# A change to a kernel

A Trainium2 kernel in raw Bass. Each change is traced through the code before it is run; then its result is given, and at the end why.

## The inputs

From the reference program:

~~~python
D_MODEL = 1024
BATCH = 1
SEQ = 2048
DEPTH = 1
D_MIX = D_MODEL
HG_HEADS = 4
HG_DK = 64
HG_DV = 64
HG_WIDTH = HG_HEADS * HG_DV
HG_CHUNK = 64
POOL_WINDOWS = (2, 4, 8, 16)
POOL_GROUPS = len(POOL_WINDOWS)
POOL_GDIM = 64
POOL_WIDTH = POOL_GROUPS * POOL_GDIM
ATT_HEADS = 8
ATT_KV_HEADS = 2
ATT_HDIM = 64
ATT_WIDTH = ATT_HEADS * ATT_HDIM
WINDOW = 128
ATT_BLOCK = WINDOW
D_FF = 2816
CONV_WIDTH = 3
EPS = 1e-6
IN_COLS = (HG_HEADS * HG_DK, HG_HEADS * HG_DK, HG_WIDTH, HG_WIDTH, POOL_WIDTH,
           ATT_WIDTH, ATT_KV_HEADS * ATT_HDIM, ATT_KV_HEADS * ATT_HDIM)
IN_SPLITS = tuple(int(s) for s in np.cumsum(IN_COLS)[:-1])
D_IN = sum(IN_COLS)
kernel_name = 'hymba_style_hybrid_block'
_drawn_inputs = setup_inputs
def setup_inputs(seed: int = 0) -> dict:
    key = jax.random.key(seed)
    ks = jax.random.split(key, 20)
    def nrm(k, shape, scale):
        return jax.random.normal(k, shape, jnp.float32) * scale
    return {
        'x': nrm(ks[0], (BATCH, SEQ, D_MODEL), 1.0),
        'c': nrm(ks[1], (BATCH, D_MODEL), 1.0),
        'w_ada': nrm(ks[2], (DEPTH, D_MODEL, 6 * D_MODEL), D_MODEL ** -0.5),
        'b_ada': nrm(ks[3], (DEPTH, 6 * D_MODEL), 0.01),
        'g_pre_mix': 1.0 + nrm(ks[4], (DEPTH, D_MODEL), 0.1),
        'g_post_mix': 1.0 + nrm(ks[5], (DEPTH, D_MODEL), 0.1),
        'w_in': nrm(ks[6], (DEPTH, D_MODEL, D_IN), D_MODEL ** -0.5),
        'hg_lb_logits': nrm(ks[7], (DEPTH, HG_HEADS * HG_DK), 1.0),
        'hg_norm': 1.0 + nrm(ks[8], (DEPTH, HG_DV), 0.1),
        'pool_w': nrm(ks[9], (DEPTH, POOL_GROUPS, POOL_GDIM, POOL_GDIM), POOL_GDIM ** -0.5),
        'pool_scale': 1.0 + nrm(ks[10], (DEPTH, POOL_WIDTH), 0.1),
        'attn_sinks': nrm(ks[11], (DEPTH, ATT_HEADS), 1.0),
        'w_out': nrm(ks[12], (DEPTH, D_MIX, D_MODEL), D_MIX ** -0.5),
        'g_pre_ffn': 1.0 + nrm(ks[13], (DEPTH, D_MODEL), 0.1),
        'g_post_ffn': 1.0 + nrm(ks[14], (DEPTH, D_MODEL), 0.1),
        'w_up': nrm(ks[15], (DEPTH, D_MODEL, 2 * D_FF), D_MODEL ** -0.5),
        'conv_w': nrm(ks[16], (DEPTH, CONV_WIDTH, 2 * D_FF), CONV_WIDTH ** -0.5),
        'conv_b': nrm(ks[17], (DEPTH, 2 * D_FF), 0.01),
        'w_down': nrm(ks[18], (DEPTH, D_FF, D_MODEL), D_FF ** -0.5),
    }
def setup_inputs(seed=0):
    import zlib
    import numpy as np
    out = dict(_drawn_inputs(seed))
    spreads = {}
    factors = {'b_ada': 3.644, 'attn_sinks': 8.0, 'conv_b': 8.0}
    for name, (base, spread) in spreads.items():
        noise = np.random.default_rng([zlib.crc32(name.encode()), seed]).standard_normal(out[name].shape)
        drawn = base * np.exp(spread * noise) if base else spread * noise
        out[name] = jnp.asarray(drawn.astype(out[name].dtype))
    for name, factor in factors.items():
        out[name] = (out[name] * factor).astype(out[name].dtype)
    return out
~~~

## The kernel

This version passes the check below. Parts that the changes do not touch are left out, as marked.

~~~python
import concourse.bass as bass
from concourse import mybir
from contextlib import ExitStack
P = 128
D = 1024
S = 2048
BT = 512
NB = S // BT
TT = BT // P
KD = D // P
DIN = 2048
FF = 2816
NFF = FF // P
FH = (8, 8, 6)
J0 = (0, 8, 16)
HH, HD = 4, 64
CH = 64
NC = BT // CH
AH, AD = 8, 64
WIN = 128
NEG = -3.0e38
EPS = 1e-6
LEVELS = (32, 16, 8, 4, 2, 1)
E_ = 16 + BT
UK = 8
RING = 4
IN_PAIRS = (2, 0, 4, 14, 10, 12, 8, 6)
U_IN, U_OUT = 16, 8
# ... lines 29 to 32 left out
UNITS = OFF_DN[2] + KD
OUT_K = ((2, 3), (0, 1), (4, 5), (6, 7))
DN_K = (((0, 1), (2, 3), (4, 5), (6, 7)),) * 2 + (((0, 1), (2,), (3, 4), (5,)),)
E_IN = U_IN
# ... lines 37 to 46 stand in the diff
        if off <= u < off + 8:
# ... lines 48 to 50 left out
class Steps:
    def __init__(self, eng, sem, base=0):
        self.eng, self.sem, self.base, self.n = eng, sem, base, 0
    def __call__(self, ins):
        self.n += 1
        ins.then_inc(self.sem, 1)
        self.eng.wait_ge(self.sem, self.base + self.n)
def hymba_block(nc, x, c, w_ada, b_ada, g_pre_mix, g_post_mix, w_in, hg_norm, pool_w, pool_scale,
# ... lines 59 to 64 left out
    ds = bass.ds
    x_d = x.rearrange("b s d -> (b s) d")
    out_d = out.rearrange("b s d -> (b s) d")
    w_ada_d = w_ada.rearrange("l (k p) n -> p (l k) n", p=P)
    w_in_d = w_in.rearrange("l (k p) n -> p (l k) n", p=P)
# ... lines 70 to 72 left out
    split_w = nc.dram_tensor("split_w", [UNITS, P, 2, UK * P], fp32, kind="Internal").ap()
    ctx = ExitStack()
    with ctx:
        def sb(name, shape, dt=fp32, at=ctx):
            return at.enter_context(nc.sbuf_tensor(name, shape, dt))
        def sem(name):
            return ctx.enter_context(nc.semaphore(name))
        hTh = sb("hTh", [P, KD, BT], f32r)
        hTl = sb("hTl", [P, KD, BT], f32r)
        wt = sb("wt", [P, RING, 2, UK, P], f32r)
        wh, wl = wt[:, :, 0, :, :], wt[:, :, 1, :, :]
        raw = sb("raw", [P, 2, UK, 256])
        res = ExitStack()
        XT = sb("XT", [P, TT, D], fp32, res)
# ... lines 87 to 91 left out
        T32 = sb("T32", [P, 2, BT])
        G = sb("G", [P, 2, D])
        ident = sb("ident", [P, P])
        ones = sb("ones", [P, P])
# ... lines 96 to 99 left out
        VT = sb("VT", [P, 90])
        CW = sb("CW", [P, 4, 2 * NFF])
        MOD = sb("MOD", [P, 48])
# ... lines 103 to 108 stand in the diff
        nsinks = sb("nsinks", [P, 2, 4])
        hn = sb("hn", [P, HD])
        PW = sb("PW", [P, 2, 2, P], f32r)
# ... lines 112 to 127 left out
        XN = sb("XN", [P, TT, D], fp32, nrm)
# ... lines 129 to 143 left out
        A = mb("A", [P, TT, HH, P])
# ... lines 145 to 148 left out
        AQ = mb("AQ", [P, AH // 2, BT])
# ... lines 150 to 152 left out
        ZB = sb("ZB", [P, 2, 2 * BT], fp32, early)
        ZR = sb("ZR", [P, 2, 2 * TT, P], fp32, early)
# ... lines 155 to 166 left out
        Y = fb("Y", [P, TT, D])
        ub = fb("ub", [P, 4, 2 + BT])
        cv = fb("cv", [P, 4, BT])
        P32 = fb("P32", [P, 2, BT])
        ffn.close()
        pre = ExitStack()
# ... lines 173 to 183 stand in the diff
          k_copied att_hi att_lo p_norm s_mm row_max probs es_ready p_tr p_copied pv_mm tile_done half_ready premul fin_r fin_done conv_done gelu_done
# ... lines 185 to 187 left out
        def split_place(u):
            chan, start, n = place(u)
            q = (u // 2) % 2
            if chan:
                return raw[:, q, :, start:start + n], wh[:, u % RING, :, :], wl[:, u % RING, :, :]
            return (raw[:, q, :, :].rearrange("p k n -> p (k n)")[:, start:start + n],
                    *(w[:, u % RING, :, :].rearrange("p k n -> p (k n)")[:, 0:n] for w in (wh, wl)))
        block = ctx.enter_context(nc.Block())
        @block.sync
# ... lines 197 to 230 stand in the diff
            def keep(u, row=None):
                n = 2 * UK * P if width(u) == UK * P else width(u)
                dst = split_w[u if row is None else row]
                src = wt[:, u % RING, :, :, :].rearrange("p a k n -> p a (k n)").bitcast(fp32)
                if n == 2 * UK * P:
                    sp.dma_start(dst, src).then_inc(s[f"kept{u % RING}"], 16)
                else:
                    sp.dma_start(dst[:, :, 0:n], src[:, :, 0:n]).then_inc(s[f"kept{u % RING}"], 16)
            def rows_of(u, i=None):
                src = split_w[u:u + 1] if i is None else split_w[ds(i * 4 + u, 1)]
# ... lines 241 to 258 left out
            def first_block():
# ... lines 260 to 263 left out
                def load_pair(q, src):
                    free_raw(q)
                    load(q % 2, src, KD)
                def load_half(q, w, k0, kt, n):
                    free_raw(q)
# ... lines 269 to 276 stand in the diff
                for f in range(3):
                    for i in range(FH[f] // 2):
                        for v in range(2):
                            col = i * 256 + J0[f] * P + v * FF
# ... lines 281 to 294 left out
            def later_block(b, last):
                ub_ = b * UNITS
                def refill(u):
                    sp.wait_ge(s["unit_done"], ub_ + (u - RING + 1))
                    fetch(u, n=width(u))
# ... lines 300 to 320 left out
            sp.wait_ge(s["out_stored"], 64 * (NB + 1))
        @block.gpsimd
        def _(pool):
            step = Steps(pool, s["pool_steps"])
            step(pool.memset(ones[:], 1.0))
# ... lines 326 to 331 stand in the diff
                n = P // (2 * w)
# ... lines 333 to 345 left out
            step(pool.affine_select(out=identb[:], in_=identb[:], compare_op=ALU.not_equal, fill=1.0, base=0,
# ... lines 347 to 353 stand in the diff
            for i, w in enumerate((2, 4, 8, 16)):
                sl = slice(64 * (i % 2), 64 * (i % 2) + 64)
# ... lines 356 to 363 left out
            step(pool.memset(PW[:].bitcast(fp32), 0.0))
            pool.memset(SS[:, 0, :, :], 0.0).then_inc(s["const_ready"], 1)
            def low(base, u):
# ... lines 367 to 379 stand in the diff
                def refill(base, u):
                    if first:
                        pool.wait_ge(s["unit_done"], base + (u - RING + 1))
                        low(base, u)
# ... lines 384 to 429 left out
            with pool.Fori(1, NB) as b:
                one_block(b, False)
        @block.tensor
        def _(pe):
            mm, tr = nc.tensor.matmul, nc.tensor.transpose
# ... lines 435 to 484 stand in the diff
                    if first:
                        pe.wait_ge(s["w_hi"], i * 4 + (u + 1))
                        pe.wait_ge(s["w_lo"], i * 4 + (u + 1))
                    else:
                        pe.wait_ge(s[f"pair{u % RING}"], (b - 1) * (16 * (UNITS // RING)) + i * 16 + 16 * (u // RING + 1))
# ... lines 490 to 496 left out
                def product_tm(u, n, ks, ph, hi, lo, first, last, bank_free=None):
# ... lines 498 to 509 left out
                    ins.then_inc(s["unit_done"], 1)
                def unit(u):
                    weights(u)
# ... lines 513 to 519 stand in the diff
                    return ins
                def token_major(xs, src, level=0):
                    if level:
                        pe.wait_ge(s["level_taken"], b * 13 + (2 * level + 1))
# ... lines 524 to 530 left out
                def level(o, tok):
# ... lines 532 to 539 left out
                    for t in range(TT):
                        for j in range(2):
                            if o:
                                col = (2 * (t % 2) + j) * P
                                ins = mm(ps[:, 4 + 2 * (o % 2) + t // 2, col:col + P],
                                         ZB[:, (o - 1) % 2, j * BT + t * P:j * BT + t * P + P],
                                         ZR[:, (o - 1) % 2, j * TT + t, :], start=True, stop=True)
                            else:
# ... lines 548 to 563 stand in the diff
                    unit(u)
                level(0, 2)
                pe.wait_ge(s["acc_taken"], eb_ + 8)
                token_major((2,), [lambda i: UT[:, 2, i * P:i * P + P]])
# ... lines 568 to 573 stand in the diff
                level(4, 3)
# ... lines 575 to 597 left out
                for n in range(NC):
                    r = slice(64 * (n % 2), 64 * (n % 2) + 64)
                    for h in range(HH):
                        col = (n // 2) * P + (h // 2) * 64
# ... lines 602 to 674 left out
                for a in range(2):
                    for t in range(TT):
                        ins = tr(ps[:, 4 + a, t * P:t * P + P], O[:, t, a * P:a * P + P], ident[:])
                    ins.then_inc(s["hgt_tr"], 1)
                pe.wait_ge(s["es_ready"], b * 8 + 8)
                out_unit(0)
# ... lines 681 to 687 stand in the diff
                        ins = transposed(k, k, (t,))
                        if t == TT - 1:
                            ins.then_inc(s["prep_tr"], 1)
# ... lines 691 to 696 left out
                for f in range(3):
                    with pe.Fori(0, FH[f] // 2) as i:
                        def bank(u):
# ... lines 700 to 744 left out
        def _(act):
            act.preload_act_table_set("natural_log_exp_and_others")
            def high(u):
                src, hi, _ = split_place(u)
                act.activation(hi, src, ACT.Copy).then_inc(s["w_hi"], 1)
            act.wait_ge(s["stage_taken"], 1)
            act.activation(cact[:], VT[:, 82:90], ACT.Exp, scale=-1.0).then_inc(s["act_ada"], 1)
            def next_square(t):
                act.activation(T32[:].rearrange("p a n -> p (a n)"), XN[:, t, :], ACT.Square,
                               accum_out=ss[:, 0, t:t + 1]).then_inc(s["next_sq"], 1)
            def next_inv_rms(count):
                act.wait_ge(s["next_sq"], count)
# ... lines 757 to 771 stand in the diff
                if k >= 2:
# ... lines 773 to 782 stand in the diff
                def refill(base, u, n=None):
                    if not first or (isinstance(u, int) and u >= UNITS):
                        return
                    act.wait_ge(s["unit_done"], base + (u - RING + 1))
# ... lines 787 to 792 stand in the diff
                    else:
                        off = (OFF_OUT,) + OFF_DN
                        act.wait_ge(s["unit_done"], ub_ + (off[ph] + 4 * n + 4))
# ... lines 796 to 808 left out
                def prep(z, k):
                    act.wait_ge(s["prep_tr"], b * 16 + (8 if z else 16) + k + 1)
                    bank = k if z else 4 + k % 4
                    to32((4 if z else 12) + k, ps[:, bank, :], AB[:, z, 0, k:k + 1], AB[:, z, 1, k:k + 1])
                def take(e, dst, src=None):
                    act.activation(dst, ps[:, e % 4, :] if src is None else src, ACT.Copy).then_inc(s["acc_taken"], 1)
                def done(u):
                    act.wait_ge(s["unit_done"], ub_ + (u + 1))
# ... lines 817 to 823 stand in the diff
                step(act.activation(T1[:], F[:], ACT.Abs))
                step(act.activation(T1[:], T1[:], ACT.Exp, scale=-1.0))
                act.activation(T1[:], T1[:], ACT.Ln, bias=ones[:, 0:1]).then_inc(s["softplus"], 1)
# ... lines 827 to 833 stand in the diff
                act.activation(QE[:], QE[:], ACT.Ln, bias=ones[:, 0:1]).then_inc(s["q_softplus"], 1)
# ... lines 835 to 837 left out
                act.activation(QE[:], QE[:], ACT.Exp).then_inc(s["q_exp"], 1)
# ... lines 839 to 845 stand in the diff
                act.wait_ge(s["kdd"], b + 1)
# ... lines 847 to 854 left out
                def token_tile(x_, dst):
                    act.wait_ge(s["tok_tr"], b * 7 + x_ + 1)
                    act.activation(dst, ps[:, 6 + x_ % 2, :], ACT.Copy).then_inc(s["tok_taken"], 1)
# ... lines 858 to 862 left out
                for kv in range(2):
# ... lines 864 to 895 stand in the diff
                pair_tile(5, KDT, 0)
# ... lines 897 to 952 left out
                    to32(2 + a, ps[:, 4 + a, :])
# ... lines 954 to 959 stand in the diff
                        ss[:, 1, t:t + 1] if n else oh[:, 0, t:t + 1])).then_inc(s["half_ready"], 1)
                act.wait_ge(s["t32_split"], tb + 4)
# ... lines 962 to 1045 left out
        def _(dve):
            V = nc.vector
            tt, ts, stt = V.tensor_tensor, V.tensor_scalar, V.scalar_tensor_tensor
            pre_ = Steps(dve, s["dve_up"])
# ... lines 1050 to 1099 stand in the diff
                    ins = ts(DG[:, 8 * z + n, :], ident[:], GC[:, z, n:n + 1], None, ALU.mult)
                    if n % 4 < 3:
# ... lines 1102 to 1126 stand in the diff
                    dve.wait_ge(s["prep_r"], b * TT + t + 1)
                    ts(XN[:, t, :], XT[:, t, :], rs[:, 2, t:t + 1], None, ALU.mult).then_inc(s["xn_ready"], 1)
                def split(q, k):
                    dve.wait_ge(s["t32_ready"], tb + (q + 1))
                    step(V.tensor_copy(hTh[:, k, :], T32[:, q % 2, :]))
                    tt(hTl[:, k, :], T32[:, q % 2, :], hTh[:, k, :].bitcast(fp32), ALU.subtract)\
                        .then_inc(s["t32_split"], 1)
# ... lines 1134 to 1216 left out
                for o in range(len(LEVELS) + 1):
# ... lines 1218 to 1220 left out
                    if o + 1 < len(LEVELS):
                        level_sub(o + 1)
# ... lines 1223 to 1228 stand in the diff
                    dve.wait_ge(s["dstate_mm"], b + 1)
                    for a in range(2):
                        ins = stt(SS[:, n + 1, a, :], SS[:, n, a, :], EB[:, a, n:n + 1],
# ... lines 1232 to 1248 left out
                for x_ in range(1, 8):
# ... lines 1250 to 1254 left out
                    if x_ == 4:
                        dve.wait_ge(s["o_squared"], b + 1)
                        V.tensor_reduce(oss[:, 0, :], T1o, axis=AX, op=ALU.add).then_inc(s["oss_ready"], 1)
                    if x_ == 6:
                        dve.wait_ge(s["or_ready"], b + 1)
# ... lines 1260 to 1265 stand in the diff
                step(V.tensor_copy(KT[:, :, 0:WIN], KT[:, :, BT:BT + WIN]))
                step(V.tensor_copy(VA[:, 0, :], VA[:, TT, :]))
                step(V.tensor_copy(bmask[:, 1, :, :], bmask[:, 0, :, :]))
# ... lines 1269 to 1291 left out
                for f in range(3):
                    with dve.Fori(0, FH[f] // 2) as i:
                        m = b * (2 * NFF) + i * 4 + 2 * J0[f]
                        jb = b * NFF + i * 2 + J0[f]
                        up = Steps(dve, s["dve_up"], (b * (NFF // 2) + i + J0[f] // 2) * UP_STEPS + n_pre)
                        def conv(u):
                            col = i * 2 + (J0[f] + (u % 2) + NFF * (u // 2))
# ... lines 1299 to 1333 left out
                    for n in range(2 if f else 0):
                        for t in range(TT):
# ... lines 1336 to 1341 left out
                            tt(y, y, ps[:, 4 * n + t, :], ALU.add).then_inc(s["y_added"], 1)
                for t in range(TT):
                    dve.wait_ge(s["fin_r"], b * 2 * TT + TT + t + 1)
# ... lines 1345 to 1350 stand in the diff
    import numpy as _np
# ... lines 1352 to 1364 left out
~~~

## The check

Each version is built for the chip and then run in the instruction-level simulator with its race detector on. The run must end, and the outputs must be finite and agree with the reference within bounds. A version can fail by a data race, a semaphore race, a deadlock, NaN or inf, wrong values, a read of memory that it has not written, or a refusal by the build. The simulator fills memory that was never written with NaN and refuses most reads of bytes that still belong to an earlier tile.

## Change 1, to the kernel above

~~~diff
--- before.py
+++ after.py
@@ -37,10 +37,14 @@
 E_DN0 = E_IN + U_UP[0]
 E_UP = (E_IN, E_DN0 + 2 * TT, E_DN0 + 2 * TT + U_UP[1])
 EVACS = E_UP[2] + U_UP[2]
-G_BANKS = (1, 2, 6, 7)
-ADA_SLOTS = 3
-ADA_LOADS = 6 * D // 512
-ADA_DVE = 6
+G_BANKS = (6, 7, 6, 7)
+ADA_SETS = 6 * D // 512
+ADA_PRE = 4
+ADA_AFTER = {0: 4, 1: 5, 2: 6, 4: 7, 5: 8, 6: 9, 8: 10, 9: 11}
+ADA_SLOT = ((0, 1), (2, 3), (4, 5), (6, 7), (0, 1), (2, 3), (8, 0), (1, 2), (3, 8), (0, 1), (8, 0), (1, 8))
+def ada_use(e, h):
+    slot = ADA_SLOT[e][h]
+    return slot, sum(s == slot for p in ADA_SLOT[:e] for s in p) + 1
 ACT_STEPS, DVE_STEPS, UP_STEPS, POOL_STEPS = 28, 91, 16, 21
 def place(u):
     for off, kts in ((OFF_OUT, OUT_K),) + tuple(zip(OFF_DN, DN_K)):
@@ -103,6 +107,8 @@
         AB = sb("AB", [P, 2, 2, KD])
         GC = sb("GC", [P, 2, KD])
         cact = sb("cact", [P, KD])
+        CA = sb("CA", [P, KD, 32])
+        sel = sb("sel", [P, 1])
         eps = sb("eps", [P, 1])
         sink = sb("sink", [P, AH])
         sinks = sb("sinks", [P, 2, 4])
@@ -173,11 +179,22 @@
         XN__ = sb("XN_place2", [P, TT, D], fp32, pre)
         stage = sb("stage", [P, 3, P], fp32, pre)
         PW32 = sb("PW32", [P, 2, 64], fp32, pre)
-        AW = sb("AW", [P, ADA_SLOTS, KD, 512], fp32, pre)
-        AA = sb("AA", [P, ADA_SLOTS, 512], fp32, pre)
+        sb("pre_rest_of_PV", [P, 544], fp32, pre)
+        AWQK = sb("AWQK", [P, 4, 512], fp32, pre)
+        sb("pre_B_A_VH", [P, 2 * BT + TT * HH * P + TT * 256], fp32, pre)
+        AWT = sb("AWT", [P, 4, 512], fp32, pre)
         pre.close()
+        gk = ExitStack()
+        AWG = sb("AWG", [P, 4, 512], fp32, gk)
+        gk.close()
+        quarter = lambda y: y.rearrange("p (k n) -> p k n", n=512)
+        AW = (quarter(XT[:, 0:2, :].rearrange("p t d -> p (t d)")), quarter(XT[:, 2:4, :].rearrange("p t d -> p (t d)")),
+              quarter(A[:].rearrange("p t h n -> p (t h n)")), AQ[:], quarter(ZB[:].rearrange("p a n -> p (a n)")),
+              quarter(ZR[:].rearrange("p a b n -> p (a b n)")), AWQK[:], AWT[:], AWG[:])
+        RB = lambda e: G[:, e % 4 // 2, (e % 2) * 512:(e % 2) * 512 + 512]
+        ada_bank = lambda e: e if e < ADA_PRE else 5
         ps = ctx.enter_context(nc.psum_tensor("ps", [P, 8, 512], fp32))
-        names = """ada0 ada1 ada2 ada_sum ada_steps ab_ready next_loaded next_sq next_r raw0 raw1 w_hi w_lo unit_done ada_mm params const_ready stage_tr stage_taken cact_ready mod_ready dg_ready
+        names = """ada0 ada1 ada2 ada3 ada4 ada5 ada6 ada7 ada8 ada_taken ada_col ident_ready params2 mod_read ab_ready next_loaded next_sq next_r raw0 raw1 w_hi w_lo unit_done ada_mm params const_ready stage_tr stage_taken cact_ready dg_ready
           g_mm g_taken x_loaded out_stored prep_r xn_ready prep_tr t32_ready t32_split acc_taken softplus logk k_ready qk_ready
           b_ready q_softplus q_sub q_exp q_ready bexp qe_ready kdd kdexp kd_ready lev_sub lev_exp z_ready level_mm level_taken
           tok_tr tok_taken dstate_mm state_ready pool_ready pool_mm hgo_mm hgo_taken oss_ready or_ready g_softplus g_sub g_exp o_squared o_gated o_ready hgt_tr
@@ -197,34 +214,39 @@
         def _(sp):
             def rows(dst, p0, src, n):
                 sp.dma_start(stage[p0:p0 + n, dst, :], src.rearrange("l (r q) -> (l r) q", q=P)).then_inc(s["params"], 16)
+            rows(0, 82, c, 8)
             rows(0, 0, b_ada, 48)
             rows(0, 48, g_pre_mix, 8)
             rows(0, 56, g_post_mix, 8)
             rows(0, 64, g_pre_ffn, 8)
             rows(0, 72, g_post_ffn, 8)
             rows(0, 80, pool_scale, 2)
-            rows(0, 82, c, 8)
-            sp.dma_start(stage[0:88, 1, :], conv_w[0, 0:2, :].rearrange("t (r q) -> (t r) q", q=P)).then_inc(s["params"], 16)
-            sp.dma_start(stage[0:44, 2, :], conv_w[0, 2:3, :].rearrange("t (r q) -> (t r) q", q=P)).then_inc(s["params"], 16)
-            rows(2, 44, conv_b, 44)
-            sp.dma_start(sink[:], attn_sinks.to_broadcast([P, AH])).then_inc(s["params"], 16)
-            sp.dma_start(hn[:], hg_norm.to_broadcast([P, HD])).then_inc(s["params"], 16)
+            def load(slot, src, kt):
+                sp.dma_start(raw[:, slot, 0:kt, :], src).then_inc(s[f"raw{slot}"], 16)
+            def load_ada(e, h):
+                slot, _ = ada_use(e, h)
+                sp.dma_start(AW[slot], w_ada_d[:, 4 * h:4 * h + 4, e * 512:e * 512 + 512]).then_inc(s[f"ada{slot}"], 16)
+            def load_set(e):
+                load_ada(e, 0)
+                load_ada(e, 1)
+            load_set(0)
+            sp.dma_start(XN[:], x_d[0:BT, :].rearrange("(t p) d -> p t d", p=P)).then_inc(s["next_loaded"], 16)
+            load_set(1)
+            for q in range(2):
+                load(q, w_in_d[:, :, IN_PAIRS[q] * P:IN_PAIRS[q] * P + 256], KD)
+            load_set(2)
+            load_set(3)
+            sp.dma_start(stage[0:88, 1, :], conv_w[0, 0:2, :].rearrange("t (r q) -> (t r) q", q=P)).then_inc(s["params2"], 16)
+            sp.dma_start(stage[0:44, 2, :], conv_w[0, 2:3, :].rearrange("t (r q) -> (t r) q", q=P)).then_inc(s["params2"], 16)
+            sp.dma_start(stage[44:88, 2, :], conv_b.rearrange("l (r q) -> (l r) q", q=P)).then_inc(s["params2"], 16)
+            sp.dma_start(sink[:], attn_sinks.to_broadcast([P, AH])).then_inc(s["params2"], 16)
+            sp.dma_start(hn[:], hg_norm.to_broadcast([P, HD])).then_inc(s["params2"], 16)
             for a in range(2):
                 sp.dma_start(PW32[64 * a:64 * a + 64, :, :],
-                             pool_w[0, a::2, :, :].rearrange("g c d -> c g d")).then_inc(s["params"], 16)
-            def load(slot, src, kt):
-                sp.dma_start(raw[:, slot, 0:kt, :], src).then_inc(s[f"raw{slot}"], 16)
-            for q in range(ADA_SLOTS):
-                sp.dma_start(AW[:, q, :, :], w_ada_d[:, :, q * 512:q * 512 + 512]).then_inc(s[f"ada{q}"], 16)
-                if q == 0:
-                    sp.dma_start(XN[:], x_d[0:BT, :].rearrange("(t p) d -> p t d", p=P)).then_inc(s["next_loaded"], 16)
-            for q in range(2):
-                load(q, w_in_d[:, :, IN_PAIRS[q] * P:IN_PAIRS[q] * P + 256], KD)
-            with sp.Fori(1, ADA_LOADS // ADA_SLOTS) as i:
-                for q in range(ADA_SLOTS):
-                    sp.wait_ge(s["ada_mm"], i * ADA_SLOTS + (q + 1))
-                    sp.dma_start(AW[:, q, :, :], w_ada_d[:, :, ds(i * (ADA_SLOTS * 512) + q * 512, 512)])\
-                      .then_inc(s[f"ada{q}"], 16)
+                             pool_w[0, a::2, :, :].rearrange("g c d -> c g d")).then_inc(s["params2"], 16)
+            for e in (4, 5):
+                sp.wait_ge(s["ada_mm"], e - 3)
+                load_set(e)
             sp.sem_inc(s["out_stored"], 64)
             def width(u):
                 return place(u)[2] if not place(u)[0] else UK * P
@@ -269,8 +291,28 @@
                     sp.dma_start(raw[:, q % 2, :, :].rearrange("p k n -> p (k n)")[:, 0:kt * 512]
                                  .rearrange("p (k n) -> p k n", n=512), w[:, k0:k0 + kt, n * 512:n * 512 + 512])\
                       .then_inc(s[f"raw{q % 2}"], 16)
-                for q in range(2, U_IN // 2):
+                def load_in(q):
                     load_pair(q, w_in_d[:, :, IN_PAIRS[q] * P:IN_PAIRS[q] * P + 256])
+                load_in(2)
+                load_in(3)
+                sp.wait_ge(s["prep_tr"], KD)
+                sp.wait_ge(s["ada_mm"], 5)
+                load_set(6)
+                sp.wait_ge(s["ada_mm"], 6)
+                load_set(7)
+                load_in(4)
+                sp.wait_ge(s["ada_mm"], 7)
+                load_set(8)
+                load_in(5)
+                sp.wait_ge(s["ada_mm"], 8)
+                load_set(9)
+                load_in(6)
+                sp.wait_ge(s["ada_mm"], 10)
+                load_set(10)
+                load_ada(11, 0)
+                load_in(7)
+                sp.wait_ge(s["ada_mm"], 11)
+                load_ada(11, 1)
                 for q in range(U_OUT // 2):
                     load_half(OFF_OUT // 2 + q, w_out_d, 4 * (q % 2), 4, q // 2)
                 load_x(0)
@@ -326,6 +368,10 @@
             step(pool.memset(ident[:], 0.0))
             step(pool.affine_select(out=ident[:], in_=ident[:], compare_op=ALU.not_equal, fill=1.0, base=0,
                                     pattern=[[-1, P]], channel_multiplier=1))
+            step(pool.memset(sel[:], 0.0))
+            for j in range(4):
+                step(pool.memset(sel[32 * j:32 * j + 1, :], 1.0))
+            pool.memset(eps[:], EPS).then_inc(s["ident_ready"], 1)
             step(pool.memset(hgmask[:], 0.0))
             for l, w in enumerate(LEVELS):
                 v = hgmask[:, l, :].rearrange("p (n w) -> p n w", w=w)
@@ -347,7 +393,6 @@
                                     pattern=[[-1, P]], channel_multiplier=1))
             step(pool.memset(cmask[:], 1.0))
             step(pool.memset(cmask[:].rearrange("p (n w) -> p n w", w=CH)[:, :, 0:1], 0.0))
-            step(pool.memset(eps[:], EPS))
             for par in range(2):
                 for q in range(2):
                     step(pool.memset(hsel[64 * par:64 * par + 64, q:q + 1], float(par == q)))
@@ -367,13 +412,6 @@
                 src, hi, lo = split_place(u)
                 pool.wait_ge(s["w_hi"], base + (u + 1))
                 pool.tensor_tensor(lo, src, hi.bitcast(fp32), ALU.subtract).then_inc(s["w_lo"], 1)
-            for u in range(RING):
-                low(0, u)
-            for k in range(KD):
-                pool.wait_ge(s["t32_ready"], k + 1)
-                step(pool.tensor_tensor(hTh[:, k, :], T32[:, k % 2, :], ones[:, 0:1].to_broadcast([P, BT]), ALU.mult))
-                pool.tensor_tensor(hTl[:, k, :], T32[:, k % 2, :], hTh[:, k, :].bitcast(fp32), ALU.subtract)\
-                    .then_inc(s["t32_split"], 1)
             n_pre = step.n
             def one_block(b, first):
                 ub_, eb_ = b * UNITS, b * EVACS
@@ -435,50 +473,49 @@
             def fenced(sem_, value):
                 pe.wait_ge(sem_, value)
                 pe.sem_inc(s["pe_fence"], 1)
-            pe.wait_ge(s["const_ready"], 1)
-            pe.wait_ge(s["params"], 16 * 14)
-            for i, n in enumerate((90, 88, 88)):
-                tr(ps[:, 1 + i, 0:n], stage[0:n, i, :], ident[0:n, 0:n]).then_inc(s["stage_tr"], 1)
-            def ada(i):
-                for q in range(ADA_SLOTS):
-                    pe.wait_ge(s[f"ada{q}"], i * 16 + 16)
-                    for h in range(4):
-                        col = ds(i * (4 * ADA_SLOTS) + (q * 4 + h + 64), 1)
-                        for k in range(ADA_DVE, KD):
-                            mm(ps[:, 0, col], AW[:, q, k, h * P:h * P + P], cact[:, k:k + 1],
-                               start=(k == ADA_DVE), stop=(k == KD - 1))
-                    pe.wait_ge(s["ada_sum"], i * ADA_SLOTS + (q + 1))
-                    for h in range(4):
-                        col = ds(i * (4 * ADA_SLOTS) + (q * 4 + h), 1)
-                        last = mm(ps[:, 0, col], AA[:, q, h * P:h * P + P], ones[:, 0:1], start=True, stop=True)
-                    last.then_inc(s["ada_mm"], 1)
-            pe.sem_inc(s["ada_mm"], ADA_SLOTS)
+            pe.wait_ge(s["ident_ready"], 1)
+            pe.wait_ge(s["params"], 16 * 7)
+            tr(ps[:, 1, 0:90], stage[0:90, 0, :], ident[0:90, 0:90]).then_inc(s["stage_tr"], 1)
+            def ada_rows(e):
+                for h in range(2):
+                    slot, use = ada_use(e, h)
+                    pe.wait_ge(s[f"ada{slot}"], 16 * use)
+                    for j in range(4):
+                        ins = mm(ps[32 * j:32 * j + 32, ada_bank(e), :], CA[:, 4 * h + j, :], AW[slot][:, j, :],
+                                 start=(h == 0), stop=(h == 1))
+                ins.then_inc(s["ada_mm"], 1)
+            def ada_columns(e):
+                pe.wait_ge(s["ada_taken"], e + 1)
+                bank, col = (e, 0) if e < ADA_PRE else (4, 256 + 4 * (e - ADA_PRE))
+                for n in range(4):
+                    ins = mm(ps[:, bank, col + n:col + n + 1], RB(e)[:, n * P:n * P + P], sel[:], start=True, stop=True)
+                ins.then_inc(s["ada_col"], 1)
+            def prep_tiles(k):
+                for t in range(TT):
+                    ins = tr(ps[:, 4 + k % 4, t * P:t * P + P], XN[:, t, k * P:k * P + P], ident[:])
+                ins.then_inc(s["prep_tr"], 1)
             pe.wait_ge(s["cact_ready"], 1)
-            ada(0)
+            ada_rows(0)
+            ada_rows(1)
+            ada_columns(0)
+            ada_columns(1)
             pe.wait_ge(s["xn_ready"], TT)
             for k in range(4):
-                for t in range(TT):
-                    ins = tr(ps[:, 4 + k, t * P:t * P + P], XN[:, t, k * P:k * P + P], ident[:])
-                ins.then_inc(s["prep_tr"], 1)
-            ada(1)
+                prep_tiles(k)
+            ada_rows(2)
+            ada_rows(3)
+            ada_columns(2)
+            ada_columns(3)
+            pe.wait_ge(s["params2"], 16 * 7)
+            for i in (1, 2):
+                tr(ps[:, i, 256:344], stage[0:88, i, :], ident[0:88, 0:88]).then_inc(s["stage_tr"], 1)
+            for k in range(4, KD):
+                pe.wait_ge(s["t32_ready"], k - 3)
+                prep_tiles(k)
             def gate_rows(i):
                 pe.wait_ge(s["dg_ready"], i + 1)
                 mm(ps[:, G_BANKS[i], :], ones[:], DG[:, 4 * i:4 * i + 4, :].rearrange("p a n -> p (a n)"),
                    start=True, stop=True).then_inc(s["g_mm"], 1)
-            pe.wait_ge(s["ab_ready"], 1)
-            ada(2)
-            for k in range(4, KD):
-                pe.wait_ge(s["t32_ready"], k - 3)
-                for t in range(TT):
-                    ins = tr(ps[:, 4 + k % 4, t * P:t * P + P], XN[:, t, k * P:k * P + P], ident[:])
-                ins.then_inc(s["prep_tr"], 1)
-            pe.wait_ge(s["stage_taken"], 3)
-            gate_rows(0)
-            gate_rows(1)
-            ada(3)
-            pe.wait_ge(s["t32_ready"], KD)
-            gate_rows(2)
-            gate_rows(3)
             def one_block(b, first):
                 ub_, eb_, tb = b * UNITS, b * EVACS, b * 20 + 8
                 def weights(u, i=0):
@@ -513,7 +550,14 @@
                     if u >= 4:
                         pe.wait_ge(s["acc_taken"], eb_ + (u - 3))
                     for k in range(KD):
+                        if u == 0:
+                            pe.wait_ge(s["t32_split"], tb - 8 + k + 1)
                         k_tile(u % RING, k)
+                    if first:
+                        if u - 1 in ADA_AFTER:
+                            ada_columns(ADA_AFTER[u - 1])
+                        if u in ADA_AFTER:
+                            ada_rows(ADA_AFTER[u])
                 def transposed(k, bank, tiles):
                     for t in tiles:
                         ins = tr(ps[:, bank, t * P:t * P + P], XN[:, t, k * P:k * P + P], ident[:])
@@ -548,16 +592,15 @@
                                 col = 4 * t + 2 * j
                                 ins = mm(ps[:, 4, col:col + 2], R[:, j, t * P:t * P + P], hsel[:], start=True, stop=True)
                     ins.then_inc(s["level_mm"], 1)
-                pe.wait_ge(s["t32_split"], tb)
+                if first:
+                    pe.wait_ge(s["const_ready"], 1)
+                    pe.wait_ge(s["ab_ready"], 1)
+                    pe.wait_ge(s["stage_taken"], 3)
                 for u in range(6):
-                    if u == 0:
-                        pe.wait_ge(s["mod_ready"], 1)
-                        pe.wait_ge(s["g_taken"], 2)
                     if u < 4:
                         pe.wait_ge(s["y_added"], b * 16 + (u + 1))
                     unit(u)
                 pe.wait_ge(s["y_added"], b * 16 + 8)
-                pe.wait_ge(s["g_taken"], 4)
                 pe.wait_ge(s["acc_taken"], eb_ + 6)
                 token_major((0, 1), [two_tiles(UT, 0, g) for g in range(2)])
                 for u in (6, 7):
@@ -568,6 +611,8 @@
                 for o in range(1, 4):
                     for u in (6 + 2 * o, 7 + 2 * o):
                         unit(u)
+                    if first and o == 2:
+                        pe.wait_ge(s["mod_read"], 1)
                     level(o, 3)
                 for u in (14, 15):
                     unit(u)
@@ -681,7 +726,16 @@
                 for u in range(1, U_OUT):
                     if u == 4:
                         pe.wait_ge(s["t32_ready"], tb + 4)
+                        if first:
+                            pe.wait_ge(s["g_taken"], 4)
                     out_unit(u)
+                    if first and u in (2, 3):
+                        if u == 2:
+                            pe.wait_ge(s["att_lo"], b * 8 + 8)
+                        else:
+                            pe.wait_ge(s["g_taken"], 2)
+                        for i in (2 * u - 4, 2 * u - 3):
+                            gate_rows(i)
                 for t in range(TT):
                     pe.wait_ge(s["xn_ready"], b * 8 + 4 + t + 1)
                     for k in range(4):
@@ -757,15 +811,24 @@
                 act.activation(ss[:, 0, :], ss[:, 0, :], ACT.Ln, scale=1.0 / D, bias=eps[:]).then_inc(s["next_sq"], 1)
                 act.wait_ge(s["next_sq"], count + 1)
                 act.activation(rs[:, 0, :], ss[:, 0, :], ACT.Exp, scale=-0.5).then_inc(s["next_r"], 1)
+            def ada_take(e):
+                act.wait_ge(s["ada_mm"], e + 1)
+                act.activation(RB(e), ps[:, ada_bank(e), :], ACT.Copy).then_inc(s["ada_taken"], 1)
+            act.wait_ge(s["ident_ready"], 1)
+            ada_take(0)
             act.wait_ge(s["next_loaded"], 16)
             for t in range(TT):
                 if t:
                     act.wait_ge(s["next_sq"], t)
                 next_square(t)
             next_inv_rms(TT)
+            ada_take(1)
             for u in range(RING):
                 act.wait_ge(s[f"raw{u // 2}"], 16)
                 high(u)
+            ada_take(2)
+            ada_take(3)
+            act.wait_ge(s["const_ready"], 1)
             act.wait_ge(s["ab_ready"], 1)
             for k in range(KD):
                 act.wait_ge(s["prep_tr"], k + 1)
@@ -773,10 +836,6 @@
                     act.wait_ge(s["t32_split"], k - 1)
                 act.activation(T32[:, k % 2, :], ps[:, 4 + k % 4, :], ACT.Identity, scale=AB[:, 0, 0, k:k + 1],
                                bias=AB[:, 0, 1, k:k + 1]).then_inc(s["t32_ready"], 1)
-            for i in range(4):
-                act.wait_ge(s["g_mm"], i + 1)
-                act.activation(G[:, i // 2, (i % 2) * 512:(i % 2) * 512 + 512], ps[:, G_BANKS[i], :], ACT.Copy)\
-                   .then_inc(s["g_taken"], 1)
             def one_block(b, first):
                 ub_, eb_, tb = b * UNITS, b * EVACS, b * 20 + 8
                 step = Steps(act, s["act_steps"], b * ACT_STEPS)
@@ -787,6 +846,10 @@
                     act.wait_ge(s[f"kept{u % RING}"], base * 4 + 16 * (u // RING))
                     act.wait_ge(s[f"raw{(u // 2) % 2}"], base * 4 + 16 * (1 + u // 4))
                     high(u if n is None else n)
+                def refill_in(u):
+                    refill(ub_, u + 4)
+                    if first and u in ADA_AFTER:
+                        ada_take(ADA_AFTER[u])
                 def tile_done(ph, n, t):
                     if t < TT - 1:
                         act.wait_ge(s["tile_done"], b * 24 + (6 * ph + 3 * n + t + 1))
@@ -817,7 +880,7 @@
                 for u in range(2):
                     done(u)
                     take(u, F[:, u, :])
-                    refill(ub_, u + 4)
+                    refill_in(u)
                 act.wait_ge(s["acc_taken"], eb_ + 2)
                 if not first:
                     act.wait_ge(s["fin_done"], b * 8)
@@ -827,7 +890,7 @@
                 for u in (2, 3):
                     done(u)
                     take(u, Q[:, u - 2, :])
-                    refill(ub_, u + 4)
+                    refill_in(u)
                 act.wait_ge(s["acc_taken"], eb_ + 4)
                 step(act.activation(QE[:], Q[:], ACT.Abs))
                 step(act.activation(QE[:], QE[:], ACT.Exp, scale=-1.0))
@@ -839,7 +902,7 @@
                 for u in (4, 5):
                     done(u)
                     take(u, UT[:, u - 4, :])
-                    refill(ub_, u + 4)
+                    refill_in(u)
                 act.wait_ge(s["b_ready"], b * 2 + 2)
                 step(act.activation(EB[:], B[:].rearrange("p a (n w) -> p a n w", w=CH)[:, :, :, CH - 1], ACT.Exp))
                 act.activation(T1[:], B[:], ACT.Exp).then_inc(s["bexp"], 1)
@@ -864,32 +927,32 @@
                     for ph in range(2):
                         act.activation(KT[64 * ph:64 * ph + 64, kv, WIN:], F[64 * kv:64 * kv + 64, 0, :], ACT.Copy)\
                            .then_inc(s["k_copied"], 1)
-                refill(ub_, 10)
+                refill_in(6)
                 done(7)
                 take(7, UT[:, 2, :])
-                refill(ub_, 11)
+                refill_in(7)
                 pair_tile(0, VH, 0)
                 pair_tile(1, VH, 1)
                 for u in (8, 9):
                     done(u)
                     take(u, AQ[:, u - 8, :])
-                    refill(ub_, u + 4)
+                    refill_in(u)
                 token_tile(2, VA[:, 1:, :].rearrange("p t n -> p (t n)"))
                 level_exp(1)
                 for u in (10, 11):
                     done(u)
                     take(u, AQ[:, u - 8, :])
-                    refill(ub_, u + 4)
+                    refill_in(u)
                 level_exp(2)
                 for u in (12, 13):
                     done(u)
                     take(u, PV[:, u - 12, 16:])
-                    refill(ub_, u + 4)
+                    refill_in(u)
                 level_exp(3)
                 for u in (14, 15):
                     done(u)
                     take(u, UT[:, u - 14, :])
-                    refill(ub_, u + 4)
+                    refill_in(u)
                 level_exp(4)
                 pair_tile(3, GT, 0)
                 pair_tile(4, GT, 1)
@@ -954,6 +1017,11 @@
                 refill(ub_, OFF_OUT + 4)
                 for u in range(5, 7):
                     refill(ub_, OFF_OUT + u)
+                if first:
+                    for i in range(4):
+                        act.wait_ge(s["g_mm"], i + 1)
+                        act.activation(G[:, i // 2, (i % 2) * 512:(i % 2) * 512 + 512], ps[:, G_BANKS[i], :], ACT.Copy)\
+                           .then_inc(s["g_taken"], 1)
                 def half_squares(t, n):
                     tile_done(0, n, t)
                     act.activation(T32[:, n, :], ps[:, 4 * n + t, :], ACT.Square, accum_out=(
@@ -1050,50 +1118,27 @@
             def fenced(sem_, value):
                 dve.wait_ge(sem_, value)
                 dve.sem_inc(s["dve_fence"], 1)
-            dve.wait_ge(s["const_ready"], 1)
             dve.sem_inc(s["conv_done"], 4)
             dve.sem_inc(s["y_added"], 8)
-            dve.wait_ge(s["params"], 16 * 14)
-            pre_(V.tensor_copy(sinks[:].rearrange("p g (par j) -> p g par j", par=2),
-                               sink[:].rearrange("p (g j par) -> p g par j", g=2, j=2)))
-            pre_(ts(nsinks[:], sinks[:], -1.0, None, ALU.mult))
-            for q in range(2):
-                r = slice(64 * q, 64 * q + 64)
-                pre_(V.tensor_copy(PW[r, 0, :, r], PW32[r]))
-                pre_(tt(PW[r, 1, :, r], PW32[r], PW[r, 0, :, r].bitcast(fp32), ALU.subtract))
-            dve.wait_ge(s["stage_tr"], 3)
+            dve.wait_ge(s["stage_tr"], 1)
             V.tensor_copy(VT[:], ps[:, 1, 0:90]).then_inc(s["stage_taken"], 1)
-            V.tensor_copy(CW[:, 0:2, :].rearrange("p a n -> p (a n)"), ps[:, 2, 0:88]).then_inc(s["stage_taken"], 1)
-            V.tensor_copy(CW[:, 2:4, :].rearrange("p a n -> p (a n)"), ps[:, 3, 0:88]).then_inc(s["stage_taken"], 1)
-            dve.wait_ge(s["stage_taken"], 3)
+            dve.wait_ge(s["stage_taken"], 1)
             dve.wait_ge(s["act_ada"], 1)
             pre_(ts(cact[:], cact[:], 1.0, None, ALU.add))
             pre_(V.reciprocal(cact[:], cact[:]))
-            tt(cact[:], cact[:], VT[:, 82:90], ALU.mult).then_inc(s["cact_ready"], 1)
-            def ada(i):
-                for q in range(ADA_SLOTS):
-                    dve.wait_ge(s[f"ada{q}"], i * 16 + 16)
-                    dve.wait_ge(s["ada_mm"], i * ADA_SLOTS + (q + 1))
-                    sum_ = Steps(dve, s["ada_steps"], (i * ADA_SLOTS + q) * (ADA_DVE - 1))
-                    sum_(ts(AA[:, q, :], AW[:, q, 0, :], cact[:, 0:1], None, ALU.mult))
-                    for k in range(1, ADA_DVE):
-                        ins = stt(AA[:, q, :], AW[:, q, k, :], cact[:, k:k + 1], AA[:, q, :], ALU.mult, ALU.add)
-                        if k < ADA_DVE - 1:
-                            sum_(ins)
-                        else:
-                            ins.then_inc(s["ada_sum"], 1)
-            dve.wait_ge(s["cact_ready"], 1)
-            ada(0)
+            tt(CA[:], cact[:].unsqueeze(2).to_broadcast([P, KD, 32]), VT[:, 82:90].unsqueeze(2).to_broadcast([P, KD, 32]),
+               ALU.mult).then_inc(s["cact_ready"], 1)
             dve.wait_ge(s["next_r"], 1)
             for t in range(TT):
                 ts(XN[:, t, :], XN[:, t, :], rs[:, 0, t:t + 1], None, ALU.mult).then_inc(s["xn_ready"], 1)
+            for u in range(RING):
+                src, hi, lo = split_place(u)
+                dve.wait_ge(s["w_hi"], u + 1)
+                tt(lo, src, hi.bitcast(fp32), ALU.subtract).then_inc(s["w_lo"], 1)
             def scale_and_shift(z):
                 sh, sc = (MOD[:, 24 * z + 8 * i:24 * z + 8 * i + 8] for i in range(2))
                 pre_(stt(AB[:, z, 0, :], sc, 1.0, VT[:, 48 + 16 * z:56 + 16 * z], ALU.add, ALU.mult))
                 return pre_(V.tensor_copy(AB[:, z, 1, :], sh)) if z else V.tensor_copy(AB[:, z, 1, :], sh)
-            def modulation(lo, hi):
-                pre_(tt(MOD[:, lo:hi], ps[:, 0, lo:hi], VT[:, lo:hi], ALU.add))
-                pre_(tt(MOD[:, lo:hi], ps[:, 0, 64 + lo:64 + hi], MOD[:, lo:hi], ALU.add))
             def diagonals(z):
                 pre_(tt(GC[:, z, :], MOD[:, 24 * z + 16:24 * z + 24], VT[:, 56 + 16 * z:64 + 16 * z], ALU.mult))
                 for n in range(8):
@@ -1102,25 +1147,34 @@
                         pre_(ins)
                     else:
                         ins.then_inc(s["dg_ready"], 1)
-            ada(1)
-            dve.wait_ge(s["ada_mm"], 2 * ADA_SLOTS + ADA_SLOTS)
-            modulation(0, 24)
+            dve.wait_ge(s["ada_col"], ADA_PRE)
+            pre_(tt(MOD[:, 0:16].rearrange("p (a n) -> p a n", n=4), ps[:, 0:4, 0:4],
+                    VT[:, 0:16].rearrange("p (a n) -> p a n", n=4), ALU.add))
             scale_and_shift(0).then_inc(s["ab_ready"], 1)
-            ada(2)
-            diagonals(0)
+            def split_first(k):
+                dve.wait_ge(s["t32_ready"], k + 1)
+                pre_(V.tensor_copy(hTh[:, k, :], T32[:, k % 2, :]))
+                tt(hTl[:, k, :], T32[:, k % 2, :], hTh[:, k, :].bitcast(fp32), ALU.subtract).then_inc(s["t32_split"], 1)
+            for k in range(4):
+                split_first(k)
+            dve.wait_ge(s["stage_tr"], 3)
+            V.tensor_copy(CW[:, 0:2, :].rearrange("p a n -> p (a n)"), ps[:, 1, 256:344]).then_inc(s["stage_taken"], 1)
+            V.tensor_copy(CW[:, 2:4, :].rearrange("p a n -> p (a n)"), ps[:, 2, 256:344]).then_inc(s["stage_taken"], 1)
+            for k in range(4, KD):
+                split_first(k)
+            dve.wait_ge(s["const_ready"], 1)
+            dve.wait_ge(s["params2"], 16 * 7)
+            pre_(V.tensor_copy(sinks[:].rearrange("p g (par j) -> p g par j", par=2),
+                               sink[:].rearrange("p (g j par) -> p g par j", g=2, j=2)))
+            pre_(ts(nsinks[:], sinks[:], -1.0, None, ALU.mult))
+            for q in range(2):
+                r = slice(64 * q, 64 * q + 64)
+                pre_(V.tensor_copy(PW[r, 0, :, r], PW32[r]))
+                pre_(tt(PW[r, 1, :, r], PW32[r], PW[r, 0, :, r].bitcast(fp32), ALU.subtract))
             pre_(V.reciprocal(corr[:], corr[:]))
             for a in range(2):
                 pre_(ts(corr[:, a, :], corr[:, a, :], wcol[:, a:a + 1], 1.0, ALU.mult, ALU.max))
-            with dve.Fori(3, ADA_LOADS // ADA_SLOTS) as i:
-                ada(i)
-            dve.wait_ge(s["ada_mm"], ADA_LOADS + ADA_SLOTS)
-            modulation(24, 48)
-            dve.sem_inc(s["mod_ready"], 1)
-            scale_and_shift(1)
-            diagonals(1)
-            n_pre = pre_.n
-            dve.wait_ge(s["g_mm"], 4)
-            with dve.Fori(0, NB) as b:
+            def one_block(b, first):
                 eb_, tb = b * EVACS, b * 20 + 8
                 step = Steps(dve, s["dve_steps"], b * DVE_STEPS)
                 def normalise(t):
@@ -1223,6 +1277,9 @@
                         level_mul(o + 1)
                     if o == 4:
                         row_max(0)
+                    if first and o == 1:
+                        dve.wait_ge(s["ada_col"], ADA_SETS)
+                        tt(MOD[:, 16:48], ps[:, 4, 256:288], VT[:, 16:48], ALU.add).then_inc(s["mod_read"], 1)
                 normalised(0)
                 row_max(1)
                 for n in range(NC):
@@ -1260,6 +1317,12 @@
                         dve.wait_ge(s["o_gated"], b + 1)
                         tt(heads(O[:]), heads(O[:]), oss[:, 1, :].unsqueeze(2).to_broadcast([P, 16, HD]), ALU.mult)\
                             .then_inc(s["o_ready"], 1)
+                if first:
+                    dve.wait_ge(s["mod_read"], 1)
+                    diagonals(0)
+                    scale_and_shift(1)
+                    diagonals(1)
+                n_pre = pre_.n
                 for a in range(2):
                     split(2 + a, a)
                 step(V.tensor_copy(SS[:, 0, :, :], SS[:, NC, :, :]))
@@ -1345,6 +1408,9 @@
                     step(stt(XN[:, t, :], Y[:, t, :], rs[:, 3, t:t + 1], G[:, 1, :], ALU.mult, ALU.mult))
                     tt(XT[:, t, :], XT[:, t, :], XN[:, t, :], ALU.add).then_inc(s["fin_done"], 1)
                 assert step.n == DVE_STEPS, step.n
+            one_block(0, True)
+            with dve.Fori(1, NB) as b:
+                one_block(b, False)
 _INS = ["x", "c", "w_ada", "b_ada", "g_pre_mix", "g_post_mix", "w_in", "hg_norm", "pool_w", "pool_scale", "attn_sinks",
         "w_out", "g_pre_ffn", "g_post_ffn", "w_up", "conv_w", "conv_b", "w_down"]
 def kernel(**inputs):
~~~

### Trace

1. The diff, in order.
 - Constants: `G_BANKS` becomes (6,7,6,7). There are 12 ada sets in half-slots 0..8; `ADA_AFTER` ties sets 4..11 to units 0,1,2,4,5,6,8,9.
 - SBUF: `CA`, `sel`, `AWQK`, `AWT` and `AWG` are new. XT, A, AQ, ZB, ZR and G are also borrowed.
 - Semaphores: ada0..8, ada_taken, ada_col, ident_ready, params2 and mod_read are new; mod_ready and others go.
 - sync: loads are reordered, and sets 6..11 are interleaved with `load_in`.
 - pool: `sel` and `eps` move earlier; the first splits leave it.
 - tensor: ada rows go to banks 0..3 and 5, columns to banks 0..3 and 4. Stage transposes 1 and 2 go to banks 1 and 2. The gates move behind out units 2 and 3.
 - scalar: `ada_take`, `refill_in`, later gate copies.
 - vector: first splits, MOD in two parts, `one_block(0, True)`.

2. Slot reuse. Set 4 (0,1) waits `ada_mm` 1 and set 5 (2,3) waits 2. Set 6 (8,0) waits 5, when set 4 has read slot 0. Set 7 (1,2) waits 6, set 8 (3,8) waits 7, set 9 (0,1) waits 8. Set 10 (8,0) and half 0 of set 11 (slot 1) wait 10; the last half (slot 8) waits 11, after set 10 read slot 8. Each wait covers the previous reader, and `16 * use` counts per slot.

3. Who else owns those bytes? Each slot is 4*512 = 2048 floats. A is 4*4*128, AQ 4*512, ZB 2*1024, ZR 2*8*128: all 2048. AQ is last read by set 8 after unit 5 and first taken at unit 8. ZB and ZR serve only set 2. AWG starts where `XN_place2` starts, and its first load waits `prep_tr` 8, so XN's transposes are complete. XT reloads follow the out-weight loads, whose raw slots are freed only by splits that wait on later units. The full overlay map is left out, so the other tenants of AWG, AWQK and AWT cannot be checked.

4. Does the interleaving deadlock? sync reaches `ada_mm` 5 after `load_in(3)`, and set 4 runs after unit 0. `load_in(4)` needs units 4 and 5 split, hence unit_done 2. Set 7 after unit 4 was issued before that load. `load_in(5)` needs units 6 and 7 split, hence unit_done 4. `load_in(6)` needs unit_done 6; set 9 after unit 6 is already issued. `load_in(7)` needs units 10 and 11 split, hence unit_done 8. Set 11's last half waits for set 10 after unit 8, and PE wants it only after unit 9. At unit 10 `ada_columns(11)` wants `ada_take(11)`, done in `refill_in(9)`. No cycle shows.

5. Arithmetic of a set. Partitions 32j..32j+31 receive K tiles j and 4+j, `start=(h == 0)`. The four groups sit in four quadrants of one bank; the Trainium skill's PSUM page says groups in different quadrants of a bank are independent. `sel` picks rows 0, 32, 64 and 96, so a column is the full sum. RB(e) is rewritten by set e+4 only after `ada_mm`, behind `columns(e)` in PE order. Values come out right.

6. Can the two writers of `w_lo` mix? DVE makes increments 1..4, pool the rest. Pool's fifth needs unit 0, which waits `t32_split` 8 from DVE, issued after its four lows. The order holds.

7. Bank 5 for rows: `rows(5)` follows `columns(4)`, which waited `ada_taken` 5. The last trip, `rows(11)`, follows `columns(10)`, which waited 11. ACT's read is always over first.

8. The early banks. PE issues `columns(3)`, which raises `ada_col` to 4, then `pe.wait_ge(s["params2"], 16 * 7)` and `tr(ps[:, i, 256:344], ...)` for i = 1, 2. DVE waits `ada_col` 4 and reads `ps[:, 0:4, 0:4]` in the MOD add. Does anything hold the transposes until that read ends? `params2` comes from DMAs only. PE's `ab_ready` wait stands much later, before unit 0, and the `t32_ready` wait follows the transposes. The replaced code placed `ab_ready` before `ada(2)` touched its bank again. So PE may write banks 1 and 2, all partitions, while DVE reads columns 0:4 of them. The bytes differ, but the PSUM page states that an address elsewhere in the same bank and quadrant still collides. This stays open.

9. Bank 4 later. `level(0, 2)` writes small columns of bank 4. PE then waits `acc_taken` 8, transposes token tile 2, and runs units 8 and 9. Unit 9 issues `ada_columns(10)`, writing bank 4 at 280:284. DVE's consumption of level 0 is in left-out lines. Between `level(0)` and unit 9 the printed PE waits are on ACT's takes, weights and tokens; `level(1, 3)` comes after unit 9. This is a second possible same-bank overlap, resting on unseen lines. The MOD read itself is closed by `mod_read` before `level(2)`.

10. The gates. `gate_rows(0)` and (1) follow `att_lo` 8; (2) and (3) wait `g_taken` 2; out unit 4 waits `g_taken` 4. ACT reaches them after refill 22, needing out unit 2 done. PE needs no more than that, so it moves. `AB[:, 1]` is written before the last `dg_ready`, and ACT passes `g_mm` 4 before using it.

11. `stage_taken` 3 is awaited before unit 1 writes bank 1, so the CW copies are safe. `n_pre` is taken after the last `pre_` in `one_block`, and `pre_.n` stays constant when the loop body is traced.

12. Weighing. Slots, counts and values close. What remains is step 8, an unordered PE write and DVE read of banks 1 and 2, met in the first microseconds, with step 9 as a possible second. If the race detector works by bank, the forecast is a data race; if it works by bytes, the version passes.

Verdict before the run: it fails with a data race (chance of passing: 45 in 100).

### Result

The version failed with a data race.

~~~text
PsumBankConflict: PSUM bank conflict (core 0): DVE READ(ps) and the earlier PE WRITE(ps) both use PSUM bank 1, partitions 0-31, and nothing orders them: the earlier instruction is PE instruction #66 and engine DVE is only synchronized with PE instructions through #65.
Prior Instruction I-1342 :  PE Matmult wait:S[params2]>=112 out=[dt.float32@ps_set+768:[[4096, 128], [1, 88]]] in=[dt.float32@ident_set:[[128, 88], [1, 88]], dt.float32@stage_set+128:[[384, 88], [1, 128]]] start_tensor_calc=True stop_tensor_calc=True is_transpose=True tile_size=(128, 128) tile_position=(0, 0)  update:S[stage_tr]++1
Current Instruction I-8175 : DVE TensorTensor wait:S[ada_col]>=4 out=[dt.float32@MOD_set:[[48, 128], [1, 16]]] in=[dt.float32@ps_set:[[4096, 128], [512, 4], [1, 4]], dt.float32@VT_set:[[90, 128], [1, 16]]] op=AluOpType.add  update:S[dve_up]++1
~~~

## Trying a fix

Step 8 found it: PE #66, the bank 1 stage transpose, waits only `params2` 112, against DVE's MOD read. `ab_ready` follows that read, so PE must wait for it first. Step 9's `ada_columns(10)` likely has the same slip; `level_taken` 1 likely marks level 0's read.

~~~diff
--- before.py
+++ after.py
@@ -508,4 +508,5 @@
             ada_columns(3)
             pe.wait_ge(s["params2"], 16 * 7)
+            pe.wait_ge(s["ab_ready"], 1)
             for i in (1, 2):
                 tr(ps[:, i, 256:344], stage[0:88, i, :], ident[0:88, 0:88]).then_inc(s["stage_tr"], 1)
@@ -555,4 +556,6 @@
                         k_tile(u % RING, k)
                     if first:
+                        if u == 9:
+                            pe.wait_ge(s["level_taken"], 1)
                         if u - 1 in ADA_AFTER:
                             ada_columns(ADA_AFTER[u - 1])
~~~

DVE needs only `ada_col` 4 to reach `ab_ready`, and PE has raised that already, so both early banks close without a cycle. The count of `level_taken` rests on left-out lines; 13 per block and `2 * level + 1` fit one increment for level 0, whose matmuls precede unit 9. The larger risk is a hidden fault in the overlays of the borrowed slots or in the later gate banks. Chance of passing: 66 in 100.

The patched version failed with a data race.

~~~text
RaceCondition: Single-core race (core 0)
WRITE(F) without proper synchronization with prior op READ(PW32) which is DVE instruction #37, but this WRITE is only synchronized with DVE instructions through #33.
Prior Instruction I-8225 : DVE TensorTensor wait:S[dve_up]>=15 out=[dt.float32r@PW_set+256:[[512, 64], [128, 2], [1, 64]]] in=[dt.float32@PW32_set:[[128, 64], [1, 128]], dt.float32@PW_set:[[512, 64], [128, 2], [1, 64]]] op=AluOpType.subtract  update:S[dve_up]++1
Current Instruction I-6101 : ACT Activation wait:S[unit_done]>=1 out=[dt.float32@F_set:[[1024, 128], [1, 512]]] in=[dt.float32@ps_set:[[4096, 128], [1, 512]], 0, 1, 0] func=ActivationFunctionType.Copy  update:S[acc_taken]++1
~~~

### A second try, on top of the first

The bank conflict is gone, and a fault it hid now shows. `PW32` shares bytes with `F`. ACT's `take(0, ...)` writes `F` after `unit_done` 1. Unit 0 waits `t32_split` 8, which is DVE #33: four instructions up to `CA`, four `xn_ready`, four lows, three for MOD and AB, eight in the first splits, two CW copies, eight in the last. `sinks` and `nsinks` are #34 and #35, and the `PW32` reads are #36 to #39, so nothing orders them before ACT. The change set this off by moving these reads behind the last splits; they used to come first. One repair is to have every such read finished before a signal unit 0 awaits. Moving the last four splits behind the block does so with existing counts, and covers `corr` as well.

~~~diff
--- before.py
+++ after.py
@@ -1164,6 +1164,4 @@
             V.tensor_copy(CW[:, 0:2, :].rearrange("p a n -> p (a n)"), ps[:, 1, 256:344]).then_inc(s["stage_taken"], 1)
             V.tensor_copy(CW[:, 2:4, :].rearrange("p a n -> p (a n)"), ps[:, 2, 256:344]).then_inc(s["stage_taken"], 1)
-            for k in range(4, KD):
-                split_first(k)
             dve.wait_ge(s["const_ready"], 1)
             dve.wait_ge(s["params2"], 16 * 7)
@@ -1178,4 +1176,6 @@
             for a in range(2):
                 pre_(ts(corr[:, a, :], corr[:, a, :], wcol[:, a:a + 1], 1.0, ALU.mult, ALU.max))
+            for k in range(4, KD):
+                split_first(k)
             def one_block(b, first):
                 eb_, tb = b * EVACS, b * 20 + 8
~~~

Each `pre_` waits for its own completion, so `t32_split` 5 to 8 now follow all reads of `PW32`, and `unit_done` carries that to ACT. `const_ready` and `params2` depend on pool and on DMAs already issued, so no cycle arises, and no count changes. Overlays of the borrowed slots, above all AWG while the first block runs, stay unseen and could hide a third fault. Chance of passing: 66 in 100.

The patched version passed the check.

The run confirms that both reported races are gone, in the simulator only, since the patched version was not run on a chip. The patch cures them and keeps the change. It makes the last four splits wait behind the constants' work; moving `corr` ahead of them too is more order than the message needs. The `level_taken` wait guesses at left-out lines, and no run tested it alone.

## Why change 1 failed

The first fault is the one step 8 describes. Before the change, `ab_ready` stood in front of `ada(2)`, PE's next write to the bank that the MOD add reads; the transposes now stand between `ada_columns(3)` and PE's `ab_ready` wait, so nothing holds them. The checker decides by bank and partitions, though the columns differ. A chip can be harmed if the two overlap in time: the Trainium skill's PSUM page reports the collision error and wrong reads for a TensorE write against a VectorE access in one bank and quadrant, disjoint columns included. The harm here is not run on a chip.

The second fault follows another rule: a borrowed place may be overwritten only once every access of its earlier tenant is ordered before the first write of the next. A signal covers nothing that its engine does after it, and `t32_split` 8 came before the `PW32` reads. Before the change DVE made these reads ahead of `cact_ready`, and PE waited for that before its ada and unit matmuls, so ACT's first write of `F` came after them.

The trace in hindsight. The forecast was right, and step 8 decided it; the message settles its open doubt about bank or bytes.
Step 12, "Slots, counts and values close. What remains is step 8", is false: a second race on `PW32` and `F` lay behind the first. For the same reason its last clause, that with a detector by bytes "the version passes", is false: the second race is over shared bytes, and the run with the first race removed still failed. Step 3 names the tenants of AWG, AWQK and AWT as unchecked, but does not ask about `PW32`, whose reads the change moved behind the last splits. The overlay map is left out, and only the second message shows that `F` shares its bytes.
Step 12, "in the first microseconds", is false: `ada_col` 4 needs sets 0 to 3, 8 MiB of loads, at least about 19 µs at the DMA ports' 435 GB/s.
Step 1, "`sel` and `eps` move earlier", is false for `sel`, which is new; only `eps` moves. Its "ada0..8" among the new semaphores is false for `ada0` to `ada2`, which the replaced `names` line already holds.
Step 9's second overlap in bank 4 rests on left-out DVE lines, and no message names it. It may be real; the patched version puts `pe.wait_ge(s["level_taken"], 1)` before `ada_columns(10)`, so no run shows whether it would be reported.

To carry over. When transposes or matmuls are moved into spare columns of a PSUM bank, check that they are ordered after the other engine's earlier reads and writes of that bank in the same quadrants, whatever the columns; a wait on DMA loads that were issued without waiting for those accesses does not order them. When accesses of a borrowed SBUF place are moved later, check that the signal which lets the next tenant write still comes after them.
